# A change to a kernel

A Trainium2 kernel in raw Bass. Each change is traced through the code before it is run; then its result is given, and at the end why.

## The inputs

From the reference program:

~~~python
D_MODEL = 1024
BATCH = 1
SEQ = 256
DEPTH = 2
N_META = 16
LRU_WIDTH = D_MODEL
LRU_HEADS = 4
LRU_BLOCK = LRU_WIDTH // LRU_HEADS
LRU_C = 8.0
CONV_WIDTH = 4
GDN_HEADS = 8
GDN_HEAD_DIM = 128
GDN_WIDTH = GDN_HEADS * GDN_HEAD_DIM
GDN_CHUNK = 64
AB_SPLITS = (LRU_WIDTH, 2 * LRU_WIDTH, 2 * LRU_WIDTH + 3 * GDN_WIDTH,
             2 * LRU_WIDTH + 4 * GDN_WIDTH, 2 * LRU_WIDTH + 4 * GDN_WIDTH + GDN_HEADS)
AB_IN_COLS = 2 * LRU_WIDTH + 4 * GDN_WIDTH + 2 * GDN_HEADS
AB_MIX_WIDTH = LRU_WIDTH + GDN_WIDTH
S5_GROUP = 16
S5_STATE = 64
S5_GROUPS = D_MODEL // S5_GROUP
N_EXPERTS = 64
TOP_K = 8
N_GROUPS = 8
TOPK_GROUPS = 4
EXPERT_FF = 256
SHARED_FF = 256
ROUTED_SCALE = 2.5
ALPHA = (2.0 * DEPTH) ** 0.25
BETA = (8.0 * DEPTH) ** -0.25
N_EVEN = (DEPTH + 1) // 2
N_ODD = DEPTH // 2
LN_EPS = 1e-5
NORM_EPS = 1e-6
kernel_name = 'hybrid_rglru_gdn_s5_moe_deepnorm'
~~~

The reference program's inputs, by name, type and shape:

~~~text
x: float32 [1, 256, 1024]
meta_tokens: float32 [16, 1024]
ab_w_in: float32 [1, 1024, 6160]
ab_conv_w: float32 [1, 4, 1024]
ab_conv_b: float32 [1, 1024]
lru_w_r: float32 [1, 4, 256, 256]
lru_b_r: float32 [1, 1024]
lru_w_i: float32 [1, 4, 256, 256]
lru_b_i: float32 [1, 1024]
lru_lambda: float32 [1, 1024]
gdn_conv_w: float32 [1, 4, 3072]
gdn_a_log: float32 [1, 8]
gdn_dt_bias: float32 [1, 8]
gdn_norm_w: float32 [1, 128]
ab_w_out: float32 [1, 2048, 1024]
s5_lambda_re: float32 [1, 64, 64]
s5_lambda_im: float32 [1, 64, 64]
s5_log_dt: float32 [1, 64]
s5_b_re: float32 [1, 64, 64, 16]
s5_b_im: float32 [1, 64, 64, 16]
s5_c_re: float32 [1, 64, 16, 64]
s5_c_im: float32 [1, 64, 16, 64]
s5_d: float32 [1, 1024]
s5_w_out: float32 [1, 1024, 2048]
moe_w_router: float32 [2, 1024, 64]
moe_router_bias: float32 [2, 64]
moe_w_gate: float32 [2, 64, 1024, 256]
moe_w_up: float32 [2, 64, 1024, 256]
moe_w_down: float32 [2, 64, 256, 1024]
moe_shared_w_gate: float32 [2, 1024, 256]
moe_shared_w_up: float32 [2, 1024, 256]
moe_shared_w_down: float32 [2, 256, 1024]
ln_mix_g: float32 [2, 1024]
ln_mix_b: float32 [2, 1024]
ln_ffn_g: float32 [2, 1024]
ln_ffn_b: float32 [2, 1024]
~~~

## The kernel

This version passes the check below. Parts that the changes do not touch are left out, as marked.

~~~python
import math
from contextlib import ExitStack
import numpy as np
import concourse.bass as bass
from concourse import mybir
ALU = mybir.AluOpType
ACT = mybir.ActivationFunctionType
AX_X = mybir.AxisListType.X
F32 = mybir.dt.float32
I32 = mybir.dt.int32
U32 = mybir.dt.uint32
P = 128
# ... lines 13 to 17 left out
DEPTH = 2
ALPHA = (2.0 * DEPTH) ** 0.25
# ... lines 20 to 62 left out
def assign_slots():
    slots, loads = [0, 1, 2, 3, RING - 1], []
    for i, unit in enumerate(UNITS):
        freed = FREED_ORDER.get(i, tuple(slots[j] for j in unit))
        loads.append(range(len(slots), min(len(slots) + len(freed), E)))
# ... lines 68 to 73 left out
def times_loaded(layer, j, among=range(E)):
    same = [n for n in among if SLOT_OF[n] == SLOT_OF[j]]
    return 16 * (layer * len(same) + same.index(j) + 1)
TILES = ((0, P), (P, P), (2 * P, META))
BLOCK = 512
def first_token(layer):
    return META if layer == DEPTH - 1 else 0
def token_tiles(layer):
    return TILES[:2] if layer == DEPTH - 1 else TILES
LOG1P_TERMS = 9
def view(t, at, *dims):
    flat, names = t[:, at:at + math.prod(dims)], "abcd"[:len(dims)]
    if len(dims) == 1:
        return flat
    return flat.rearrange(f"p ({' '.join(names)}) -> p {' '.join(names)}", **dict(zip(names, dims)))
SLOT = 3 * D * FF // P
GATE_UP_5 = 4 * SLOT
UPPER = GATE_UP_5 + GATE_UP
ROUTE_CONSTS = (("router_w", (DC, E)), ("router_b", (E,)), ("after", (3, T)), ("lower", (GROUPS, GROUPS)),
                ("sort_par", (2 + 2 * E + P,)), ("unit_first", (len(UNITS) + 2,)), ("spread_pos", (2, P)), ("slot_id", (2,)),
                ("tok", (T,)), ("pair_base", (P,)), ("unit_shift", (len(UNITS),)))
CONST_FLOATS = 5 * 4 * P
class Chain:
    def __init__(self, eng, sem):
        self.eng, self.sem, self.n = eng, sem, 0
    def done(self, ins):
        ins.then_inc(self.sem, 1)
# ... lines 101 to 117 stand in the diff
    link(v.scalar_tensor_tensor(out=w, in0=w, scalar=2.0, in1=e, op0=ALU.mult, op1=ALU.mult))
    link(v.tensor_tensor(w2, w, w, ALU.mult))
    link(v.tensor_scalar(out, w2, log1p_coef(LOG1P_TERMS), None, ALU.mult))
def log1p_coef(k):
    return 1.0 / ((2 * k + 1) * 4 ** k)
def log1p_terms(v, link, out, w2, ks):
    for k in ks:
        link(v.scalar_tensor_tensor(out=out, in0=out, scalar=log1p_coef(k), in1=w2, op0=ALU.add, op1=ALU.mult))
def log1p_end(v, link, out, w):
    link(v.scalar_tensor_tensor(out=out, in0=out, scalar=1.0, in1=w, op0=ALU.add, op1=ALU.mult))
def in_projection(nc, k, ctx, mem):
    place = lambda n: n if n < 4 else n + 1
    N, SLOTS_IN = len(IN_ORDER), 8
    spread_at = (36, 37, 39, 40, 42, 43, 45, 46)
    conv_at = [n for n, m in enumerate(IN_ORDER) if m < 24 or 32 <= m < 40]
    conv_w, conv_b, w_bd = mem["conv_w"], mem["conv_b"], mem["w_bd"]
# ... lines 134 to 140 stand in the diff
        sq = inner.enter_context(nc.sbuf_tensor("qk_squares", [P, 2, T], F32))
        nrm = inner.enter_context(nc.sbuf_tensor("qk_norms", [P, 2, T], F32))
        small = inner.enter_context(nc.sbuf_tensor("decay_scratch", [BD_ROWS, 5, T], F32))
        l8 = inner.enter_context(nc.sbuf_tensor("lam_scratch", [P, 4, DC], F32))
        ea = inner.enter_context(nc.sbuf_tensor("exp_a_log", [BD_ROWS, 1], F32))
        decay_rows = slice(DECAY_ROW, BD_ROWS)
        s0, s1, s2, s3 = (small[decay_rows, i, :] for i in range(4))
        beta, G, c8, eps = mem["beta_G"][0:HEADS], mem["beta_G"][decay_rows], mem["c8"], mem["eps"]
        logit, keys, gb, kb_o, sel8 = bd[decay_rows], qkv[:, 0:DC, :], mem["gb"], mem["kb_o"], mem["sel8"]
        decayed, s_bc, s_gb, s_kb = sem("decays_done"), sem("bcast_ready"), sem("g_rows_done"), sem("kb_done")
        squared, summed, rooted, normed = sem("qk_squared"), sem("qk_summed"), sem("qk_rooted"), sem("qk_normed")
        decay_in, decay_exp, act_step = sem("decay_in"), sem("decay_exp"), sem("inproj_act_step")
        loaded, h_loaded = sem("inproj_loaded"), [sem(f"h_pair{i}_loaded") for i in range(4)]
        first_w = [sem("first_w_in_low_ready"), sem("first_w_in_high_ready")]
        w_ready = [sem(f"w_in_slot{j}_ready") for j in range(SLOTS_IN)]
        started = sem("conv_started")
        proj_done, evacuated, pads_zero = sem("proj_done"), sem("proj_evacuated"), sem("pads_zero")
        conv_done, conv_step, silu_done = sem("conv_done"), sem("conv_step"), sem("silu_done")
        lam_loaded, angles, sines = sem("s5_lam_loaded"), sem("s5_angles"), sem("s5_sines")
        s5_step, prep_step, coefs = sem("s5_coef_step"), sem("s5_prep_step"), sem("s5_coefs_done")
        powers, turned, moved = sem("s5_powers_done"), sem("s5_coefs_turned"), sem("s5_coefs_moved")
        kept, spread, raw_loaded = sem("s5_coefs_kept"), sem("s5_coefs_spread"), sem("s5_raw_loaded")
        smem = dict(mem)
        for name, shape, dt in (("lam", [P, 3, S5_TILES], F32), ("par", [P, 15, S5_TILES], F32),
                                ("int", [P, S5_TILES], I32), ("coef", [P, 4, S5_TILES], F32),
                                ("cfp", [P, STEP, 2, S5_TILES], F32)):
            smem[f"s5_{name}"] = inner.enter_context(nc.sbuf_tensor(f"s5_{name}", shape, dt))
# ... lines 168 to 181 left out
        with nc.Block(no_gpsimd_drain=True) as block:
            @block.sync
            def _(sp):
# ... lines 185 to 205 left out
                for name in ("cd", "bs", "br"):
                    sp.dma_start(smem[f"s5_{name}"][:], k[f"s5_{name}"]).then_inc(raw_loaded, 16)
# ... lines 208 to 397 left out
                        step.done(dve.scalar_tensor_tensor(out=dst, in0=src[:, j:j + T], scalar=w(j), in1=dst,
                                                           op0=ALU.mult, op1=ALU.add))
                    dve.scalar_tensor_tensor(out=dst, in0=src[:, 3:3 + T], scalar=w(3), in1=dst,
                                             op0=ALU.mult, op1=ALU.add).then_inc(conv_done, 1)
                    if n == 4:
                        dve.wait_ge(evacuated, 5)
                        dve.tensor_scalar(s0, logit, hp[decay_rows, 1:2], None, ALU.add).then_inc(decay_in, 1)
                    if n % 2 == 0 and 8 <= n <= 20:
                        head_decays(n)
                    if n == 24:
                        unit_decays()
                    if n - 1 in spread_at:
                        h = spread_at.index(n - 1)
                        dve.wait_ge(s_bc, 2 * h + 2)
                        dve.tensor_tensor(kb_o[:, h, :], keys[:, h, :], row_ps[h % 2][1][:, 0:T], ALU.mult).then_inc(s_kb, 1)
                    if n % 2 == 0 and 6 <= n < 38:
                        i = n // 2 - 3
                        dve.wait_ge(rooted, i + 1)
                        link(dve.reciprocal(nrm[:, i % 2, :], nrm[:, i % 2, :]))
                        dve.tensor_tensor(qkv[:, i, :], qkv[:, i, :], nrm[:, i % 2, :], ALU.mult).then_inc(normed, 1)
def group_mixers(nc, k, ctx, mem):
    qkv, xa, y, ring = mem["qkv"], mem["xa"], mem["y"], mem["dense"]
    ident, ident2, offmask, causal = mem["ident"], mem["ident2"], mem["offmask"], mem["causal"]
    keys, queries, values = qkv[:, 0:8, :], qkv[:, 8:16, :], qkv[:, 16:24, :]
    gb, kb = mem["gb"], mem["kb_o"]
# ... lines 423 to 429 stand in the diff
        gates = view(upper, 6 * DC * T, 2 * DC, T)
        kdec = view(upper, 8 * DC * T, 3, HEADS * P)
        vbeta = view(upper, 8 * DC * T + 3 * HEADS * P, 3, HEADS * P)
        lru_t, lru_sq = xa, kb
        LT = view(mem["route_consts"], 0, 5, 4, P)
        X = view(upper, GATE_UP_5 - DC * P, 4, 4, HALF)
        Y = view(upper, GATE_UP_5, 4, 4, P)
        QK = view(upper, GATE_UP_5 + 2 * DC * P, 4, 4, P)
        near, Yn = (sb(n, [P, 4, 4, HALF]) for n in ("L_near", "Y_near"))
        far = sb("L_far", [HALF, 4, 4, HALF])
        X0, Y0, QK0 = (sb(n, [META, HEADS, META]) for n in ("X0", "Y0", "QK0"))
        o_rows = near[:].rearrange("p s h t -> p (s h t)").rearrange("p (i n) -> p i n", i=2)
        o_sq, o_rt = sb("o_sums", [P, 3, HEADS]), sb("o_roots", [P, 3, HEADS])
        pair_mats = LT[:].rearrange("p s h t -> p (s h t)")
        T1 = pair_mats[:, 0:BLOCK].rearrange("p (i n) -> p i n", i=2)
        LTo = pair_mats[:, BLOCK:4 * BLOCK].rearrange("p (i n) -> p i n", i=AHEAD)
        flat_gates = gates[:].rearrange("p c t -> p (c t)")
        r = flat_gates[:, 0:2 * BLOCK].rearrange("p (i n) -> p i n", i=2)
        flat_values = values.rearrange("p h t -> p (h t)")
        S = flat_values[:, 0:HEADS * P].rearrange("p (h d) -> p h d", h=HEADS)
        vn = flat_values[:, HEADS * P:HEADS * P + 2 * BLOCK].rearrange("p (i n) -> p i n", i=2)
        junk = Yn[:].rearrange("p s h t -> p (s h t)")[:, 0:P]
        colg, colb, kd, egl, nbeg = (sb(n, [P, 3, HEADS]) for n in ("colg", "colb", "kd", "egl", "nbeg"))
        c8, hT, norm_w = mem["c8"], mem["hT"], mem["norm_w"]
        beta, G = mem["beta_G"][0:HEADS], mem["beta_G"][DECAY_ROW:BD_ROWS]
# ... lines 455 to 1045 left out
    w_gu, _ = shared_weights(mem)
# ... lines 1047 to 1050 left out
    _, w_dn = shared_weights(mem)
# ... lines 1052 to 1060 left out
def load_first_experts(sp, k, mem, layer, js=range(FIXED)):
# ... lines 1062 to 1065 left out
def layer_norm(mem, sem, sb):
# ... lines 1067 to 1073 left out
            pe.wait_ge(squared, c + 1)
            mm = pe.matmul(sqs[:, 0:T], ones[:], sq[:, c, :], start=(c == 0), stop=(c == DC - 1))
        mm.then_inc(sq_summed, 1)
    def scalar(act):
        for c in range(DC):
            act.wait_ge(centred, c + 1)
            act.activation(sq[:, c, :], hN[:, c, :], ACT.Square).then_inc(squared, 1)
        act.wait_ge(sq_summed, 1)
        act.activation(rstd[:], sqs[:, 0:T], ACT.Ln, scale=1.0 / D, bias=eps[:, 2:3]).then_inc(logged, 1)
        act.wait_ge(logged, 1)
        act.activation(rstd[:], rstd[:], ACT.Exp, scale=-0.5).then_inc(rooted, 1)
        for c in range(DC):
            gain, shift = (ln[:, (2 + i) * DC + c:(2 + i) * DC + c + 1] for i in range(2))
            act.wait_ge(scaled, c + 1)
            act.activation(hN[:, c, :], hN[:, c, :], ACT.Identity, scale=gain, bias=shift).then_inc(out, 1)
    def vector(dve):
        dve.tensor_scalar(mean[:], sums[:, 0:T], 1.0 / D, None, ALU.mult).then_inc(meaned, 1)
        dve.wait_ge(meaned, 1)
        for c in range(DC):
            dve.tensor_tensor(hN[:, c, :], acc[:, c, :], mean[:], ALU.subtract).then_inc(centred, 1)
        dve.wait_ge(rooted, 1)
        for c in range(DC):
            dve.tensor_tensor(hN[:, c, :], hN[:, c, :], rstd[:], ALU.mult).then_inc(scaled, 1)
    return dict(tensor=tensor, scalar=scalar, vector=vector, out=out)
def rows_of(t, n):
# ... lines 1099 to 1105 stand in the diff
    for name in ("xg_zero", "going", "unit_selected", "rows_broadcast", "gates_in", "scatter_ready", "index_summed",
                 "index_ready"):
        ex[name] = sem(name)
    ex["gathered"] = [sem("gathered_even"), sem("gathered_odd")]
    ex["sh_gu"], ex["sh_act"], ex["sh_mul"] = sem("sh_gate_up"), sem("sh_silu"), sem("sh_gated")
    if layer == DEPTH - 1:
        mem["gate_up_5"] = sb("gate_up_5", [P, GATE_UP])
    return ex
def halves_ahead(layer):
    return 1 if layer == DEPTH - 1 else FC
def shared_half(pe, mem, ex, hN, bank, j, cs=range(DC)):
    q, m = divmod(j, FC)
    W, w_gu = hN.shape[-1], shared_weights(mem)[0]
    for c in cs:
        mm = pe.matmul(bank[:, 0:W], w_gu[:, c, q * FF + m * P:q * FF + (m + 1) * P], hN[:, c, :],
                       start=(c == 0), stop=(c == DC - 1))
    if cs[-1] == DC - 1:
        mm.then_inc(ex["sh_gu"], 1)
def shared_silu(act, mem, ex, banks, m, W):
    act.wait_ge(ex["sh_gu"], m + 1)
    act.activation(mem["shared_act"][:, m, 0:W], banks[m][:, 0:W], ACT.Silu).then_inc(ex["sh_act"], 1)
def shared_gate(dve, mem, ex, banks, m, W):
    dve.wait_ge(ex["sh_act"], m + 1)
    dve.wait_ge(ex["sh_gu"], FC + m + 1)
    held = mem["shared_act"][:, m, 0:W]
    dve.tensor_tensor(held, held, banks[FC + m][:, 0:W], ALU.mult).then_inc(ex["sh_mul"], 1)
# ... lines 1132 to 1143 left out
    if i >= 2:
        act.wait_ge(ex["scatter_ready"], i - 1)
    act.copy(ex["gsb"][:, i % 2], banks[1][:, 0:W]).then_inc(ex["gates_in"], 1)
def place_unit(dve, mem, ex, i, banks, W):
    dve.wait_ge(ex["gates_in"], i + 1)
    mine = mem["slot_id"][:, is_wide(i):is_wide(i) + 1]
    dve.scalar_tensor_tensor(out=ex["sg"][:, i % 4, :], in0=banks[0][:, 0:W], scalar=mine, in1=ex["gsb"][:, i % 2],
                             op0=ALU.is_equal, op1=ALU.mult).then_inc(ex["scatter_ready"], 1)
    if i > 0:
        dve.wait_ge(ex["index_ready"], i)
    dve.scalar_tensor_tensor(out=ex["hit"][:], in0=banks[0][:, 0:W], scalar=mine, in1=mem["tok"][:, 0:W],
                             op0=ALU.is_equal, op1=ALU.mult, accum_out=ex["idf"][:]).then_inc(ex["index_summed"], 1)
    dve.wait_ge(ex["index_summed"], i + 1)
    if i >= 4:
        dve.wait_ge(ex["gathered"][i % 2], 16 * ((i - 4) // 2 + 1))
    dve.tensor_scalar_add(ex["idx"][:, i % 4, :], ex["idf"][:], OUTSIDE).then_inc(ex["index_ready"], 1)
def gather(pool, mem, ex, i):
    pool.wait_ge(ex["index_ready"], i + 1)
    pool.sem_inc(ex["going"], 1)
    pool.indirect_dma_start(
        out=ex["xg"][:, i % 2, :], out_offset=None, in_=mem["rows_dram"],
        in_offset=bass.IndirectOffsetOnAxis(ap=ex["idx"][:, i % 4, :], axis=0),
        bounds_check=T - 1, oob_is_err=False).then_inc(ex["gathered"][i % 2], 16)
def norm_and_route(nc, k, mem, layer, ex):
    first, tiles = first_token(layer), token_tiles(layer)
# ... lines 1169 to 1175 stand in the diff
        row_ps = [bank[b] for b in (1, 2, 3, 7, 1, 2)]
        sh_ps = [bank[b] for b in (6, 4, 5, 3)]
        spread_ps = ((bank[1], bank[2]), (bank[7], bank[0]))
        key_ps, sort_ps = bank[5], bank[3]
        sq, mean, rstd = mem["acc"][:, :, 0:W], sb("mean", [P, W]), sb("rstd", [P, W])
        rows = rows_of(mem["acc"], 2)
        tail = sb("rows_tail", [META, D]) if NT > 2 else None
        row_tile = lambda tt: rows[:, tt, :] if tt < 2 else tail[:]
        wr, rb, after, lower = (mem[n] for n in ("router_w", "router_b", "after", "lower"))
        wg = sb("wg", [P, DC, E]) if layer == DEPTH - 1 else view(mem["gate_up_5"], 0, DC, E)
        lgT = sb("logits", [E, W]) if layer == DEPTH - 1 else mem["gate_up_5"][0:E, DC * E:DC * E + W]
        bias = sb("logit_bias", [E, 1])
        bi, mb, mr = (sb(n, [P, NT, E]) for n in ("bi", "mb", "mr"))
        sg2 = sb("sel_gates", [P, NT, 2, E])
        sel, gt = sg2[:, :, 0, :], sg2[:, :, 1, :]
        m8 = sb("m8", [P, NT * GROUPS, 8])
        gs, rk, gm = (sb(n, [P, NT, GROUPS]) for n in ("gs", "rk", "gm"))
        cmp, eq = sb("cmp", [P, NT * GROUPS, GROUPS]), sb("eq", [P, NT * GROUPS, GROUPS])
        t8, ws = sb("t8", [P, NT, 8]), sb("ws", [P, NT])
        maskT = sb("maskT", [E, W])
        cm, key, rank, extra = (sb(n, [E, 1]) for n in ("cm", "key", "rank", "extra"))
        keys, above, at_rank = (sb(n, [E, E]) for n in ("keys", "above", "at_rank"))
        row, rank2 = sb("row", [1, E]), sb("rank2", [P, 1])
        sort = mem["sort_par"]
        key_off, number, ranks, twice, extras = (sort[:, a:b] for a, b in (
# ... lines 1201 to 1210 left out
        keyed, spread, placed_by, sorted_, maxed = (sem(n) for n in (
            "keys_ready", "keys_spread", "ranks_ready", "sorted", "count_ready"))
        warmed, ordered = sem("table_held"), sem("order_ready")
# ... lines 1214 to 1398 left out
                dve.wait_ge(spread, 1)
                dve.scalar_tensor_tensor(out=above[:], in0=key_ps[0:E, 0:E], scalar=key[:, 0:1], in1=ones[0:E, 0:E],
                                         op0=ALU.is_gt, op1=ALU.mult, accum_out=rank[:]).then_inc(placed_by, 1)
                dve.wait_ge(placed_by, 1)
                dve.tensor_scalar(at_rank[:], ranks, rank[:, 0:1], None, ALU.is_equal).then_inc(placed_by, 1)
                place_unit(dve, mem, ex, 1, spread_ps[1], W)
                link(dve.tensor_scalar(extra[:], rank[:], PAIR_RANKS - 0.5, float(SLOTS // 2), ALU.is_gt, ALU.mult))
                dve.wait_ge(sorted_, 1)
                dve.tensor_copy(mem["order"][:], sort_ps[0:1, 0:E]).then_inc(ordered, 1)
                link(dve.tensor_copy(rank2[:], sort_ps[:, 2 * E:2 * E + 1]))
                dve.tensor_scalar(mem["unit_shift"][:], mem["unit_first"][:, 0:len(UNITS)], rank2[:, 0:1], None, ALU.add)
                link(dve.tensor_tensor(row[:], sort_ps[0:1, E:2 * E], extras[0:1], ALU.add))
                link(dve.tensor_reduce(rank2[0:1], row[:], AX_X, ALU.max))
                dve.tensor_copy(mem["count"][:], rank2[0:1]).then_inc(maxed, 1)
                dve.wait_ge(ex["rows_broadcast"], 2)
                link(dve.scalar_tensor_tensor(out=pg[0:E, 0:W], in0=maskT[:], scalar=extra[:, 0:1], in1=pg[0:E, 0:W],
                                              op0=ALU.mult, op1=ALU.add))
                for m in range(ahead - FC):
                    shared_gate(dve, mem, ex, sh_ps, m, W)
def experts(nc, k, mem, layer, ex, out=None):
    acc, ident, pg = mem["acc"], mem["ident"], mem["pg"]
    shift, xg, sg = mem["unit_shift"], ex["xg"], ex["sg"]
    gate_in, idf_ok, gathered = ex["gates_in"], ex["index_summed"], ex["gathered"]
    first, last, N = first_token(layer), layer == DEPTH - 1, len(UNITS)
    W = T - first
# ... lines 1424 to 1430 stand in the diff
        cb = bank[6:] + [y0b, y1b]
        xgT = sb("xgT", [P, 2, DC, P])
        sl, ac, aT, ys = sb("sl", [P, FF]), sb("ac", [P, FF]), sb("aT", [P, FC, P]), view(mem["route_consts"], 0, D)
        gu_ready, dn_ready = mem["gate_up_ready"], mem["down_ready"]
        sh_dn, sh_out = sem("sh_down"), sem("sh_out")
        hN, shared_act = mem["hT"][:, :, first:], mem["shared_act"][:, :, 0:W]
        _, sh_down_w = shared_weights(mem)
        stored = mem["rows_stored"]
        turned, ev0, ev1 = sem("turned"), sem("turned_in_a"), sem("turned_in_b")
        gu_low, dn_low = sem("gate_up_low"), sem("down_low")
        gu, sil, mul, at, ate = sem("gate_up"), sem("silu"), sem("gated_act"), sem("act_turned"), sem("act_in")
        dn, ye0, ye1, cmm, addd = sem("down"), sem("y_in_a"), sem("y_in_b"), sem("combined"), sem("added")
        summed = sem("columns_summed")
        sh_ps, ahead = (None, bank[7], y0b, y1b), halves_ahead(layer)
        spread_to = lambda i: (y0b, y1b) if i < AHEAD else (t0b, t1b)
        def piece(m):
            return slice(m % 2 * P, (m % 2 + 1) * P), m % 2, m // 2, slice(m // 2 * BLOCK, (m // 2 + 1) * BLOCK)
        rounds = more_rounds(k, mem, layer, sem, (addd, PIECES * N), PIECES, piece, dict(
            bank=bank, xg=xg, xgT=xgT, selw=ex["selw"], basew=ex["selw"][:, 1, :], gsb=ex["gsb"], hit=ex["hit"], sg=sg,
            idf=ex["idf"], idx=ex["idx"], sl=sl, ac=ac,
            aT=aT, ys=ys, gu_w=lambda e: gate_up_weights(mem, e), dn_w=lambda e: down_weights(mem, e)))
        parts = sb("row_sums", [P, 4]) if last else None
        final = final_norm(k, mem, sem, out, total, out_rows, parts, xg, xgT, addd, PIECES * N) if last else None
        with nc.Block(no_gpsimd_drain=not last) as block:
            @block.sync
# ... lines 1456 to 1735 left out
def final_norm(k, mem, sem, out, total, out_rows, parts, xg, xgT, addd, done):
# ... lines 1737 to 1785 left out
    return dict(loads=loads, sync=sync, hold_root=hold_root, scalar=scalar, vector=vector)
def more_rounds(k, mem, layer, sem, main, PIECES, piece, buf):
# ... lines 1788 to 1791 left out
    W, last = T - first_token(layer), layer == DEPTH - 1
# ... lines 1793 to 1801 left out
    def over_items(eng, longest, item, new_round=None, at_end=None):
        with eng.If(longest > SLOTS):
# ... lines 1804 to 1812 left out
            if at_end:
                at_end()
# ... lines 1815 to 1830 left out
    def tensor(pe, longest, summed):
# ... lines 1832 to 1879 left out
        over_items(pe, longest, item, at_end=None if last else sums_again)
    def scalar(act, longest, at_end=None):
# ... lines 1882 to 1892 left out
        over_items(act, longest, item, at_end=at_end)
# ... lines 1894 to 1930 left out
    return dict(longest=longest, sync=sync, pool=pool, tensor=tensor, scalar=scalar, vector=vector)
# ... lines 1932 to 1986 left out
def s5_powers(pool, link, mem, done):
    par, pw, cfp, coef, rho = (mem[f"s5_{n}"] for n in ("par", "pw", "cfp", "coef", "rho"))
# ... lines 1989 to 2003 left out
def s5_output_weights(pool, link, k, mem):
    J = S5_TILES
    pw, coef, cd, bs, out = (mem[f"s5_{n}"] for n in ("pw", "coef", "cd", "bs", "out"))
# ... lines 2007 to 2063 left out
    link(pool.memset(cosT[:, :, 0:1], 1.0))
    link(pool.memset(sinT[:, :, 0:1], 0.0))
    twice(par[:, 4, :], par[:, 5, :], par[:, 4, :], par[:, 5, :])
    twice(cosT[:, :, 1], sinT[:, :, 1], par[:, 4, :], par[:, 5, :])
    m = 1
    while 2 * m < STEPS:
        twice(cosT[:, :, 2 * m], sinT[:, :, 2 * m], cosT[:, :, m], sinT[:, :, m])
        m *= 2
        n = min(m, STEPS - m) - 1
        if n:
            ca, sa = (table[:, :, q, m].unsqueeze(2).broadcast_to([P, J, n]) for q in range(2))
            ci, si = (table[:, :, q, 1:1 + n] for q in range(2))
            co, so = (table[:, :, q, m + 1:m + 1 + n] for q in range(2))
            t = scratch[:].rearrange("p i n -> p (i n)")[:, 0:J * n].rearrange("p (j n) -> p j n", j=J)
            link(pool.tensor_tensor(t, si, sa, ALU.mult))
            link(pool.tensor_tensor(co, ci, ca, ALU.mult))
            link(pool.tensor_tensor(co, co, t, ALU.subtract))
            link(pool.tensor_tensor(t, ci, sa, ALU.mult))
            link(pool.tensor_tensor(so, si, ca, ALU.mult))
            link(pool.tensor_tensor(so, so, t, ALU.add))
    pool.dma_start(k["s5_table_dram"], table[:]).then_inc(mem["turns_stored"], 16)
def s5_buffers(ctx, nc, mem):
    sb = lambda name, shape: ctx.enter_context(nc.sbuf_tensor(f"s5_{name}", shape, F32))
    J = S5_TILES
    mem["s5"] = {"cw": sb("cw", [P, STEP, J, 2, QUAD]),
                 "wb": sb("wb", [P, STEP, 2, DC, P]), "turns": sb("turns", [P, J, 2, STEPS]),
# ... lines 2090 to 2098 stand in the diff
    near = near_weights(mem)
    for i, src in enumerate((k["s5_cb_dram"], k["s5_c0"], k["s5_cw_dram"][0], k["s5_cw_dram"][1])):
        sp.dma_start(near[:, i], src).then_inc(mem["near_loaded"], 16)
def load_s5(sp, k, mem):
    s5 = mem["s5"]
    half = S5_TILES // 2
    sp.dma_start(s5["cw"][:, 2], k["s5_cw_dram"][2]).then_inc(s5["third_loaded"], 16)
    sp.dma_start(s5["eye"][:], k["s5_eye"]).then_inc(s5["d_loaded"], 16)
    sp.dma_start(mem["s5_d"][:], k["s5_d"]).then_inc(s5["d_loaded"], 16)
    sp.wait_ge(mem["wb_stored"], 16 * 16)
    halves = lambda t, i: t.rearrange("p l q (h a) m -> p h (l q) (a m)", h=2)[:, i]
    sp.dma_start(halves(s5["wb"][:], 0), halves(k["s5_wb_dram"], 0)).then_inc(s5["wb_low"], 16)
    sp.dma_start(s5["turns"][:, 0:half], k["s5_table_dram"][:, 0:half]).then_inc(s5["turns_low"], 16)
    for i in (0, 1, 3):
        sp.dma_start(s5["cw"][:, i], k["s5_cw_dram"][i]).then_inc(s5["far_loaded"], 16)
    sp.dma_start(halves(s5["wb"][:], 1), halves(k["s5_wb_dram"], 1)).then_inc(s5["wb_high"], 16)
    sp.dma_start(s5["turns"][:, half:], k["s5_table_dram"][:, half:]).then_inc(s5["turns_high"], 16)
def s5_near_terms(pe, mem, late):
    s5, held = mem["s5"], near_weights(mem)
    pe.wait_ge(mem["near_loaded"], 64)
    if late:
        pe.wait_ge(s5["third_loaded"], 16)
    last = (STEP - 1) * QUAD
    for a in range(DC):
        for q in range(2):
            for b in range(4):
                j = 4 * a + b
                out = s5["near"][:].rearrange("p i n -> p (i n)")[QUAD * b:QUAD * (b + 1), a * P:(a + 1) * P]
                if late:
                    mm = pe.matmul(out[:, last:], held[:, 0, j, q, :], s5["cw"][:, 2, j, q, :],
                                   start=(q == 0), stop=(q == 1))
                else:
                    mm = pe.matmul(out[:, 0:last].rearrange("p (i n) -> p i n", i=STEP - 1), held[:, 0, j, q, :],
                                   held[:, 1:STEP, j, q, :], start=(q == 0), stop=(q == 1))
    if late:
        mm.then_inc(s5["near_ready"], 1)
def s5_skip_terms(pool, mem):
    s5 = mem["s5"]
    pool.memset(s5["rho"][:, :, 0], 0.0).then_inc(s5["rho_ready"], 1)
    pool.tensor_copy(s5["rho"][:, :, 1:], mem["s5_rho"][:].unsqueeze(2).broadcast_to([P, S5_TILES, STEPS - 1])).then_inc(
        s5["rho_ready"], 1)
    pool.wait_ge(s5["d_loaded"], 32)
    pool.tensor_tensor(s5["skip"][:], s5["eye"][:].unsqueeze(1).broadcast_to([P, DC, QUAD]),
                       mem["s5_d"][:].unsqueeze(2).broadcast_to([P, DC, QUAD]), ALU.mult).then_inc(s5["skip_ready"], 1)
def s5_mixer(nc, k, mem, ex, buffers):
    hT, ring = mem["hT"], mem["dense"]
    with ExitStack() as outer:
        first = first_token(DEPTH - 1)
# ... lines 2147 to 2157 stand in the diff
            R = 2
            x_ps = mem["psum"][:, 0:4]
            y_ps = [mem["bank"][4 + b][:, 0:T].rearrange("p (n l) -> p n l", l=STEP) for b in range(R)]
            near = sb("near_sb", [P, DC, STEP, QUAD])
            quads = lambda name: sb(name, [P, R, 2, 4, STEPS])
            by_cos, by_sin, z, z_cos, z_sin, state = (quads(n) for n in (
                "in_by_cos", "in_by_sin", "z", "z_by_cos", "z_by_sin", "state"))
            kept, xs, spun, joined, scanned = sem("near_kept"), sem("inputs"), sem("in_spun"), sem("in_joined"), sem("scanned")
            back, stated, yy, gel = sem("z_spun"), sem("states"), sem("y"), sem("gelu")
            hq = hT[:].rearrange("p a (n l) -> p a n l", l=STEP)
            cos_of = lambda a: turns[:, 4 * a:4 * a + 4, 0, :].unsqueeze(1).broadcast_to([P, 2, 4, STEPS])
            sin_of = lambda a: turns[:, 4 * a:4 * a + 4, 1, :].unsqueeze(1).broadcast_to([P, 2, 4, STEPS])
            flat = lambda v: v.rearrange("p b n -> p (b n)")
            x_all = x_ps[:, :, 0:2 * STEPS].rearrange("p b (q n) -> p q b n", q=2)
            norm = layer_norm(mem, sem, sb)
            value_bank = lambda m: mem["bank"][6 + m][:, 0:W]
            with nc.Block(no_gpsimd_drain=True) as block:
                @block.gpsimd
                def _(pool):
                    s5_skip_terms(pool, mem)
                @block.sync
                def _(sp):
                    load_s5(sp, k, mem)
                    sp.wait_ge(s5["near_ready"], 1)
                    for b in range(2):
                        sp.dma_start(ring[:, b], w_out[:, :, b * BLOCK:(b + 1) * BLOCK]).then_inc(w_ready[b], 16)
                @block.tensor
                def _(pe):
                    def inputs(a):
                        pe.wait_ge(norm["out"], a + 1)
                        pe.wait_ge(s5["wb_low"] if a < DC // 2 else s5["wb_high"], 16)
# ... lines 2189 to 2226 left out
                    for a in range(DC):
# ... lines 2228 to 2230 left out
                        if a == 1:
                            pe.wait_ge(s5["far_loaded"], 48)
# ... lines 2233 to 2248 left out
                def _(dve):
                    norm["vector"](dve)
                    dve.wait_ge(s5["near_ready"], 1)
                    dve.wait_ge(s5["skip_ready"], 1)
                    terms = s5["near"][:].rearrange("p i n -> p (i n)").rearrange("p (a i n) -> p a i n", a=DC, i=STEP)
                    dve.tensor_tensor(near[:, :, 0, :], terms[:, :, 0, :], s5["skip"][:], ALU.add).then_inc(kept, 1)
                    dve.tensor_copy(near[:, :, 1:, :], terms[:, :, 1:, :]).then_inc(kept, 1)
                    dve.wait_ge(s5["rho_ready"], 2)
                    def spin(a):
                        if a % (DC // 2) == 0:
                            dve.wait_ge(s5["turns_low"] if a == 0 else s5["turns_high"], 16)
# ... lines 2260 to 2290 left out
        with ExitStack() as inner:
            sem = glu
            mem["experts"] = ex.enter_context(nc.sbuf_tensor("experts1", [P, 4, 3 * D * FF // P], F32))
            ps, sums = mem["bank"][0:4], mem["bank"][4]
            val = inner.enter_context(nc.sbuf_tensor("glu_val", [P, DC, W], F32))
            sig = inner.enter_context(nc.sbuf_tensor("glu_sig", [P, 2, W], F32))
# ... lines 2297 to 2335 left out
                            act.activation(sig[:, m % 2, :], product(m), ACT.Sigmoid).then_inc(taken, 1)
                @block.vector
                def _(dve):
                    for m in range(DC):
                        dve.wait_ge(taken, DC + m + 1)
                        dve.tensor_tensor(val[:, m, :], val[:, m, :], sig[:, m % 2, :], ALU.mult).then_inc(mul, 1)
                        dve.wait_ge(mul, m + 1)
                        dve.scalar_tensor_tensor(out=hN[:, m, :], in0=hN[:, m, :], scalar=ALPHA, in1=val[:, m, :],
                                                 op0=ALU.mult, op1=ALU.add).then_inc(added, 1)
def trunk(nc, k, out, phases=4):
    with ExitStack() as ctx:
        sb = lambda name, shape, dt=F32: ctx.enter_context(nc.sbuf_tensor(name, shape, dt))
        sem = lambda name: ctx.enter_context(nc.semaphore(name))
        mem = {
            "hT": sb("hT", [P, DC, T]), "dense": sb("dense_ring", [P, 2, DC, BLOCK]),
            "ident": sb("ident", [P, P]), "ones": sb("ones", [P, P]), "eps": sb("eps", [P, 3]),
            "ln_par": sb("ln_par", [P, 8 * DC]), "s5_d": sb("s5_d", [P, DC]),
            "s5_rho": sb("s5_rho", [P, S5_TILES]),
            "consts_loaded": sem("consts_loaded"), "rows_stored": sem("rows_stored"), "expert_consts": sem("expert_consts_loaded"),
            "router_loaded": sem("router_loaded"), "shared_gate_up_ready": sem("shared_gate_up_ready"),
            "shared_down_ready": sem("shared_down_ready"),
            "cw_stored": sem("s5_weights_stored"),
            "turns_stored": sem("s5_turns_stored"), "wb_stored": sem("s5_inputs_spread"), "near_loaded": sem("s5_near_loaded"),
            "fed_stored": [sem("s5_inputs_even_stored"), sem("s5_inputs_odd_stored")], "rows_dram": k["rows_dram"],
            "gate_up_ready": [sem(f"gate_up_{slot}_ready") for slot in range(RING)],
            "down_ready": [sem(f"down_{slot}_ready") for slot in range(RING)],
# ... lines 2362 to 2367 stand in the diff
        with nc.Block(no_gpsimd_drain=True) as block:
            @block.vector
            def _(dve):
                dve.memset(mem["ones"][:], 1.0).then_inc(ones_set, 1)
        early = ctx.enter_context(ExitStack())
        low = mem["route_consts"] = ctx.enter_context(nc.sbuf_tensor("route_consts", [P, CONST_FLOATS], F32, side="right"))
        upper = mem["upper"] = early.enter_context(nc.sbuf_tensor("upper", [P, UPPER], F32, side="right"))
        for i, (name, dims) in enumerate(ROUTE_CONSTS):
            mem[name] = view(low, sum(math.prod(d) for _, d in ROUTE_CONSTS[:i]), *dims)
        mem["sort_par"] = mem["sort_par"][0:E]
        mem["experts"], mem["gate_up_5"] = view(upper, 0, 4, SLOT), upper[:, GATE_UP_5:]
        with ExitStack() as mix:
            msb = lambda name, shape, dt=F32: mix.enter_context(nc.sbuf_tensor(name, shape, dt))
            mem |= {
                "qkv": view(upper, 0, 24, T), "xa": view(upper, 3 * DC * T, DC, T), "y": msb("y", [P, 2 * DC, T]),
                "bd": msb("bd", [BD_ROWS, T]), "gb": view(upper, 4 * DC * T, HEADS, T),
                "kb_o": view(upper, 5 * DC * T, HEADS, T),
                "ident2": msb("ident2", [P, HALF]), "conv_w": msb("conv_w", [P, 32, CONV]), "conv_b": msb("conv_b", [P, DC]),
                "w_bd": msb("w_bd", [P, DC, DECAY_ROW + HEADS]), "offmask": msb("offmask", [P, LEVELS, HALF]),
                "causal": msb("causal", [P, P]), "sel8": msb("sel8", [BD_ROWS, HEADS, P]), "lru_b": msb("lru_b", [P, 16]),
                "lru_lam": msb("lru_lam", [P, DC]), "head_par": msb("head_par", [BD_ROWS, 2]),
                "norm_w": msb("norm_w", [P, 1]), "beta_G": msb("beta_G", [BD_ROWS, T]), "c8": msb("c8", [P, DC]),
                "lru_w_ready": mix.enter_context(nc.semaphore("lru_w_ready")),
            }
            in_projection(nc, k, mix, mem)
# ... lines 2393 to 2398 left out
        ex = ctx.enter_context(ExitStack())
        def moe(layer):
            with ExitStack() as held:
                exchange = expert_exchange(nc, mem, layer, held)
                norm_and_route(nc, k, mem, layer, exchange)
                experts(nc, k, mem, layer, exchange, out)
# ... lines 2405 to 2407 left out
        buffers = ctx.enter_context(ExitStack())
# ... lines 2409 to 2438 left out
        "after": (t[None, None, :] > tile_tok[:, :, None]).astype(f),
# ... lines 2440 to 2448 left out
def layout(a):
# ... lines 2450 to 2474 left out
    for layer in range(DEPTH):
# ... lines 2476 to 2480 left out
    r["ln_out"] = np.stack([turned(a["ln_ffn_g"][DEPTH - 1]), a["ln_ffn_b"][DEPTH - 1]])
    r["router_w"] = a["moe_w_router"].reshape(DEPTH, DC, P, E).transpose(0, 2, 1, 3)
    r["router_b"] = a["moe_router_bias"]
    rows = lambda w: w.reshape(DEPTH, E, P, DC, FF)
    r["moe_gate_up"] = np.concatenate([rows(a["moe_w_gate"]), rows(a["moe_w_up"])], axis=-1).reshape(DEPTH, E, P, GATE_UP)
    r["moe_down"] = last_turned(a["moe_w_down"]).reshape(DEPTH, E, FC, P, D).transpose(0, 1, 3, 2, 4).reshape(DEPTH, E, P, FC * D)
# ... lines 2487 to 2491 left out
    for name in ("re", "im"):
# ... lines 2493 to 2496 left out
        c0.append(cw.reshape(P, S5_TILES, QUAD))
        b, c = a[f"s5_b_{name}"][0], a[f"s5_c_{name}"][0]
        bs.append(b.reshape(S5_TILES, P, 16).transpose(1, 0, 2))
        br.append(b.reshape(DC, 4, 2, STATES, 16).transpose(1, 2, 4, 0, 3).reshape(P, DC, STATES))
        cd.append(c.reshape(S5_TILES, 2, 16, STATES).transpose(1, 3, 0, 2).reshape(P, S5_TILES, 16))
# ... lines 2502 to 2522 left out
~~~

## The check

Each version is built for the chip and then run in the instruction-level simulator with its race detector on. The run must end, and the outputs must be finite and agree with the reference within bounds. A version can fail by a data race, a semaphore race, a deadlock, NaN or inf, wrong values, a read of memory that it has not written, or a refusal by the build. The simulator fills memory that was never written with NaN and refuses most reads of bytes that still belong to an earlier tile.

## Change 1, to the kernel above

~~~diff
--- before.py
+++ after.py
@@ -101,17 +101,23 @@
         self.n += 1
         self.eng.wait_ge(self.sem, self.n)
 class Signals:
-    def __init__(self, nc, prefix=""):
-        self.nc, self.prefix, self.held = nc, prefix, []
+    def __init__(self, nc, numbers, prefix="", at_end=False):
+        self.nc, self.numbers, self.prefix, self.held, self.at_end = nc, numbers, prefix, [], at_end
     def __enter__(self):
         return self
     def __call__(self, name):
-        self.held.append(self.nc.alloc_semaphore(self.prefix + name))
+        self.held.append(self.nc.alloc_semaphore(self.prefix + name, num=self.numbers[len(self.held)]))
         return self.held[-1]
     def __exit__(self, *failed):
         if not failed[0]:
             self.nc.clear_and_free_semaphores(self.held)
-            self.nc.all_engine_barrier()
+            if self.at_end:
+                self.nc.all_engine_barrier()
+ODD_STAGE, EVEN_STAGE, EXCHANGE, PROJECTION = 45, 52, 13, 8
+def stage_numbers(nc):
+    free = sorted(nc.free_semaphores)[-(ODD_STAGE + EVEN_STAGE + EXCHANGE):]
+    odd, even, both = free[:ODD_STAGE], free[ODD_STAGE:-EXCHANGE], free[-EXCHANGE:]
+    return dict(odd=odd, even=even, exchange=both, projection=odd[-PROJECTION:])
 def log1p_start(v, link, out, e, w, w2):
     link(v.tensor_scalar_add(w, e, 2.0))
     link(v.reciprocal(w, w))
@@ -134,7 +140,7 @@
     qkv, xa, y, bd = mem["qkv"], mem["xa"], mem["y"], mem["bd"]
     hT, ring, ones = mem["hT"], mem["dense"], mem["ones"]
     with ExitStack() as inner:
-        sem = inner.enter_context(Signals(nc))
+        sem = inner.enter_context(Signals(nc, mem["numbers"]["odd"]))
         upper, low = mem["upper"], mem["route_consts"]
         cin = view(low, 2 * DC * STATES + STEP * 2 * S5_TILES, 4, T + CONV - 1)
         ps, sums = mem["bank"][0:4], mem["bank"][4:6]
@@ -423,7 +429,7 @@
     JOIN, AHEAD = LEVELS, 6
     SETS = [(1, 0, 4), (1, 4, 4), (2, 0, 4), (2, 4, 4), (0, 0, 8)]
     with ExitStack() as inner:
-        sem = inner.enter_context(Signals(nc))
+        sem = inner.enter_context(Signals(nc, mem["numbers"]["even"]))
         sb = lambda name, shape: inner.enter_context(nc.sbuf_tensor(name, shape, F32))
         bank = mem["bank"]
         upper = mem["upper"]
@@ -1099,7 +1105,7 @@
     return t[:].rearrange("p c t -> p (c t)")[:, 0:n * D].rearrange("p (t d) -> p t d", t=n)
 def expert_exchange(nc, mem, layer, held):
     W = T - first_token(layer)
-    sem = held.enter_context(Signals(nc, f"x{layer}_"))
+    sem = held.enter_context(Signals(nc, mem["numbers"]["exchange"], f"x{layer}_", layer == DEPTH - 1))
     sb = lambda name, shape, dt=F32: held.enter_context(nc.sbuf_tensor(f"x{layer}_{name}", shape, dt))
     ex = {"xg": sb("xg", [P, 2, D]), "selw": sb("selw", [P, AHEAD, P]), "gsb": sb("gsb", [P, 2, W]), "hit": sb("hit", [P, W]),
           "sg": sb("sg", [P, 4, W]), "idf": sb("idf", [P, 1]), "idx": sb("idx", [P, 4, 1], I32)}
@@ -1169,7 +1175,7 @@
     W, NT = T - first, len(tiles)
     hN, ident, pg, ones, ln, eps = mem["hT"][:, :, first:], mem["ident"], mem["pg"], mem["ones"], mem["ln_par"], mem["eps"]
     with ExitStack() as inner:
-        sem = inner.enter_context(Signals(nc, f"r{layer}_"))
+        sem = inner.enter_context(Signals(nc, mem["numbers"]["odd"], f"r{layer}_"))
         sb = lambda name, shape, dt=F32: inner.enter_context(nc.sbuf_tensor(f"r{layer}_{name}", shape, dt))
         bank = mem["bank"]
         sums, sqs, lg_ps, bias_ps, sc_ps, rank_ps, both_ps = (bank[b] for b in (4, 5, 6, 7, 0, 5, 3))
@@ -1424,7 +1430,7 @@
     PIECES = 2 * FC if last else DC
     total, out_rows = rows_of(mem["acc"], 2), rows_of(mem["hT"], 2)
     with ExitStack() as inner:
-        sem = inner.enter_context(Signals(nc, f"e{layer}_"))
+        sem = inner.enter_context(Signals(nc, mem["numbers"]["even"], f"e{layer}_", layer == DEPTH - 1))
         sb = lambda name, shape, dt=F32: inner.enter_context(nc.sbuf_tensor(f"e{layer}_{name}", shape, dt))
         bank = mem["bank"]
         t0b, t1b, gub, atb, y0b, y1b = bank[:6]
@@ -2090,9 +2096,7 @@
                  "rho": sb("rho_steps", [P, J, STEPS]), "skip": sb("skip", [P, DC, QUAD]),
                  "eye": sb("eye", [P, QUAD]),
                  "near": mem["psum"][:, 6:8]}
-    mem["s5"] |= {n: ctx.enter_context(nc.semaphore(f"s5_{n}")) for n in (
-        "third_loaded", "d_loaded", "wb_low", "wb_high", "turns_low", "turns_high", "far_loaded",
-        "near_ready", "skip_ready", "rho_ready")}
+    mem["s5"] |= mem["s5_signals"]
 def near_weights(mem):
     return mem["dense"][:].rearrange("p i c n -> p (i c n)").rearrange("p (x j q s) -> p x j q s", x=4, j=S5_TILES, q=2)
 def load_near(sp, k, mem):
@@ -2147,11 +2151,11 @@
         W, FS = T - first, first // STEP
         hN = hT[:, :, first:]
         yT = mem["acc"][:, :, 0:W]
-        glu = outer.enter_context(Signals(nc, "glu_"))
+        glu = outer.enter_context(Signals(nc, mem["numbers"]["projection"], "glu_"))
         w_ready = [glu("w_even"), glu("w_odd")]
         w_out = k["s5_w_out"].rearrange("(c p) n -> p c n", p=P)
         with ExitStack() as inner:
-            sem = inner.enter_context(Signals(nc, "s5_"))
+            sem = inner.enter_context(Signals(nc, mem["numbers"]["odd"], "s5_"))
             sb = lambda name, shape, dt=F32: inner.enter_context(nc.sbuf_tensor(f"s5_{name}", shape, dt))
             s5 = mem["s5"]
             cw, wb, rho, turns = s5["cw"], s5["wb"], s5["rho"], s5["turns"]
@@ -2362,6 +2366,10 @@
             "gate_up_low_ready": [sem(f"gate_up_low_{slot}_ready") for slot in range(RING)],
             "down_low_ready": [sem(f"down_low_{slot}_ready") for slot in range(FIXED)],
         }
+        mem["s5_signals"] = {n: sem(f"s5_{n}") for n in (
+            "third_loaded", "d_loaded", "wb_low", "wb_high", "turns_low", "turns_high", "far_loaded",
+            "near_ready", "skip_ready", "rho_ready")}
+        mem["numbers"] = stage_numbers(nc)
         mem["psum"] = ctx.enter_context(nc.psum_tensor("banks", [P, 8, BLOCK], F32))
         mem["bank"] = [mem["psum"][:, b] for b in range(8)]
         ones_set = sem("ones_set")
~~~

### Trace

1. Hunks in order.
- `Signals` takes a list of numbers. The k-th name takes `numbers[k]`, and `__exit__` clears and frees but runs `all_engine_barrier()` only if `at_end`.
- `stage_numbers` cuts the top 110 free numbers into odd (45), even (52) and exchange (13). `projection` is the last 8 of odd.
- `in_projection` takes odd and `group_mixers` takes even.
- `expert_exchange` takes exchange, and `at_end` holds in layer 1.
- `norm_and_route` takes odd. `experts` takes even, and `at_end` holds in layer 1.
- `s5_buffers` reads `mem["s5_signals"]` instead of making ten semaphores.
- `s5_mixer` takes projection for `glu` and odd for the inner stage.
- `trunk` makes the ten s5 semaphores and `mem["numbers"]` early.
No tile, PSUM bank, shape or access pattern changes.

2. Are the number lists long enough? In `in_projection` the printed names count as follows.
- `decayed`, `s_bc`, `s_gb`, `s_kb` make 4, and the qk four make 8.
- `decay_in`, `decay_exp`, `act_step` make 11, `loaded` 12 and `h_loaded` 16.
- `first_w` makes 18, `w_ready` 26 and `started` 27.
- `proj_done`, `evacuated`, `pads_zero` make 30, and the conv/silu three make 33.
- The lam/angles/sines three make 36, `s5_step`, `prep_step`, `coefs` 39, `powers`, `turned`, `moved` 42, and `kept`, `spread`, `raw_loaded` 45.
The last index is 44, inside `ODD_STAGE = 45`. The exchange has eight looped names, two `gathered` and three `sh_`, which is 13 and the last index is 12. Both fit exactly.

3. Does `experts` fit in 52? The printed names are these.
- `sh_dn`, `sh_out`, `turned`, `ev0`, `ev1`, `gu_low`, `dn_low` make 7.
- `gu` to `ate` make 12, `dn` to `addd` make 17, and `summed` makes 18.
`more_rounds` and `final_norm` take the rest from the same `sem` in unprinted lines. The list of `group_mixers` is unprinted as well. Nothing printed exceeds 52.

4. Can two live holders claim one number? Live together are the exchange with route, and the exchange with experts. These slices are disjoint by construction.
In `s5_mixer`, `glu` holds odd[37:45] while the inner stage takes odd[0:]. The inner names are `kept`, `xs`, `spun`, `joined`, `scanned`, `back`, `stated`, `yy`, `gel`, which is 9. `layer_norm` uses about eight more: `squared`, `sq_summed`, `centred`, `logged`, `rooted`, `scaled`, `meaned` and `out`. About 17 is well below 37, so the inner stage stops before index 37.
`glu` shows `w_even`, `w_odd`, `taken`, `mul`, `added`. The rest of its list is not printed, against a room of 8.

5. Can a semaphore made after the reservation take a reserved number? `ones_set` and `lru_w_ready` are allocated after `mem["numbers"]` without a number. The reserved ones are the highest 110 in `sorted(nc.free_semaphores)`.
The allocator's choice is not visible. If it hands out low numbers first, the persistent group sits low. That group is about a dozen single semaphores, two `fed_stored`, the ring lists and ten s5 ones. Space likely remains between it and the top 110. The early move of the ten s5 semaphores takes them out of the reservation altogether. This leaves a residual build risk and shows no failure.

6. Does a clear race with the next stage, now that the barrier after it is gone? Take `in_projection` to `group_mixers`. The clear of odd follows the end of the stage's Block, so no wait of the stage remains if the block end joins the engines. Nothing printed shows that join. The passing code depended on it equally, because its barrier stood after the clear and so did not protect earlier waits.
The following stage increments only even numbers and semaphores of `trunk`. A late clear of odd touches none of them.

7. When is odd reused? The next owner is `norm_and_route` of layer 0. Between them runs the Block of `group_mixers`. The clearing engine issues the clear before it enters that Block, and every engine meets at that Block's end. So clear, then block-end join, then first odd increment is an ordered chain.
Even has the same shape. It is cleared after `group_mixers`, the route Block of layer 0 intervenes, and then `experts` of layer 0 uses it.

8. The later stages follow.
- Odd from route 0 is cleared, then the `experts` 0 Block runs, then the s5 inner stage and `glu` use odd.
- The `w_ready` semaphores, used by `sp.dma_start(ring[:, b], ...)` in the s5 inner Block, are projection numbers. Their last clear was before `experts` 0, so that chain holds too.
- The s5 inner stage clears odd[0:17]. The glu Block uses odd[37:45], so the two are disjoint. Route 1 then reuses odd[0:] after the glu Block.
- Even from `experts` 0 passes the s5, glu and route 1 Blocks before `experts` 1.
- Exchange 0 is cleared at the end of moe 0. Exchange 1 starts after the s5 and glu Blocks.

9. One adjacent pair shares a list: `glu` clears odd[37:45] and route 1 comes directly after. Does route reach index 37? Seven of its names are printed: `keyed`, `spread`, `placed_by`, `sorted_`, `maxed`, `warmed`, `ordered`. `layer_norm` style names add about eight. The declarations in lines 1201 to 1210 are left out. A collision needs more than 37 names in total, thus over thirty there. That is possible in ten lines and not shown. If it happened, the clear after glu could meet an increment of route, which would be a semaphore race. This is the weakest place.

10. Did the dropped barrier also order memory? Stage tensors are freed and their bytes reused by the next stage. All Blocks but that of `experts` 1 carry `no_gpsimd_drain=True`, so Pool work there needs its own waits. In the s5 inner Block the last Pool writes increment `rho_ready` and `skip_ready`, and Vector waits for 2 and 1. The `turns_stored` DMA signals a trunk semaphore, which no stage clears. Gathers signal `gathered`, which belongs to the exchange and outlives the route stage. No printed Pool access is left hanging on the removed barrier. `unit_shift` is written on Vector without a semaphore in route, and the Vector side of the Block end is unchanged.

11. The final stage: `experts` 1 and exchange 1 clear with `at_end` true, so engines join after those clears. Route 1's clear precedes both.

12. Weighing: the alternation leaves a whole Block between each clear and the next use of the number, wherever the printed lines let it be counted. The riskiest new access is route 1 reusing odd after glu, guarded by `projection=odd[-PROJECTION:]` if route has at most 37 names. A pass is forecast, with a semaphore race there as the leading alternative and a build refusal over numbers behind it.

Verdict before the run: it passes the check (chance of passing: 75 in 100).

### Result

The version passed the check. It also gave the right result on a Trainium2 chip.

## Why change 1 passed

A near version failed with a semaphore race:

~~~text
SemaphoreRace: SP (I-1997) increments semaphore 138:w_out_b_lru_ready from 0 to 16 but is not ordered after Pool (I-1993), which cleared it: on hardware the increment may land before that and be discarded.
~~~

From that version to this one (the hunks that bear on the fault; 3 others are left out):

~~~diff
--- before.py
+++ after.py
@@ -102,14 +102,21 @@
         self.eng.wait_ge(self.sem, self.n)
 class Signals:
-    def __init__(self, nc, prefix=""):
-        self.nc, self.prefix, self.held = nc, prefix, []
+    def __init__(self, nc, numbers, prefix="", at_end=False):
+        self.nc, self.numbers, self.prefix, self.held, self.at_end = nc, numbers, prefix, [], at_end
     def __enter__(self):
         return self
     def __call__(self, name):
-        self.held.append(self.nc.alloc_semaphore(self.prefix + name))
+        self.held.append(self.nc.alloc_semaphore(self.prefix + name, num=self.numbers[len(self.held)]))
         return self.held[-1]
     def __exit__(self, *failed):
         if not failed[0]:
             self.nc.clear_and_free_semaphores(self.held)
+            if self.at_end:
+                self.nc.all_engine_barrier()
+ODD_STAGE, EVEN_STAGE, EXCHANGE, PROJECTION = 45, 52, 13, 8
+def stage_numbers(nc):
+    free = sorted(nc.free_semaphores)[-(ODD_STAGE + EVEN_STAGE + EXCHANGE):]
+    odd, even, both = free[:ODD_STAGE], free[ODD_STAGE:-EXCHANGE], free[-EXCHANGE:]
+    return dict(odd=odd, even=even, exchange=both, projection=odd[-PROJECTION:])
 def log1p_start(v, link, out, e, w, w2):
     link(v.tensor_scalar_add(w, e, 2.0))
@@ -134,5 +141,5 @@
     hT, ring, ones = mem["hT"], mem["dense"], mem["ones"]
     with ExitStack() as inner:
-        sem = inner.enter_context(Signals(nc))
+        sem = inner.enter_context(Signals(nc, mem["numbers"]["odd"]))
         upper, low = mem["upper"], mem["route_consts"]
         cin = view(low, 2 * DC * STATES + STEP * 2 * S5_TILES, 4, T + CONV - 1)
@@ -423,5 +430,5 @@
     SETS = [(1, 0, 4), (1, 4, 4), (2, 0, 4), (2, 4, 4), (0, 0, 8)]
     with ExitStack() as inner:
-        sem = inner.enter_context(Signals(nc))
+        sem = inner.enter_context(Signals(nc, mem["numbers"]["even"]))
         sb = lambda name, shape: inner.enter_context(nc.sbuf_tensor(name, shape, F32))
         bank = mem["bank"]
@@ -1169,5 +1176,5 @@
     hN, ident, pg, ones, ln, eps = mem["hT"][:, :, first:], mem["ident"], mem["pg"], mem["ones"], mem["ln_par"], mem["eps"]
     with ExitStack() as inner:
-        sem = inner.enter_context(Signals(nc, f"r{layer}_"))
+        sem = inner.enter_context(Signals(nc, mem["numbers"]["odd"], f"r{layer}_"))
         sb = lambda name, shape, dt=F32: inner.enter_context(nc.sbuf_tensor(f"r{layer}_{name}", shape, dt))
         bank = mem["bank"]
@@ -2147,9 +2152,9 @@
         hN = hT[:, :, first:]
         yT = mem["acc"][:, :, 0:W]
-        glu = outer.enter_context(Signals(nc, "glu_"))
+        glu = outer.enter_context(Signals(nc, mem["numbers"]["projection"], "glu_"))
         w_ready = [glu("w_even"), glu("w_odd")]
         w_out = k["s5_w_out"].rearrange("(c p) n -> p c n", p=P)
         with ExitStack() as inner:
-            sem = inner.enter_context(Signals(nc, "s5_"))
+            sem = inner.enter_context(Signals(nc, mem["numbers"]["odd"], "s5_"))
             sb = lambda name, shape, dt=F32: inner.enter_context(nc.sbuf_tensor(f"s5_{name}", shape, dt))
             s5 = mem["s5"]
@@ -2362,4 +2367,8 @@
             "down_low_ready": [sem(f"down_low_{slot}_ready") for slot in range(FIXED)],
         }
+        mem["s5_signals"] = {n: sem(f"s5_{n}") for n in (
+            "third_loaded", "d_loaded", "wb_low", "wb_high", "turns_low", "turns_high", "far_loaded",
+            "near_ready", "skip_ready", "rho_ready")}
+        mem["numbers"] = stage_numbers(nc)
         mem["psum"] = ctx.enter_context(nc.psum_tensor("banks", [P, 8, BLOCK], F32))
         mem["bank"] = [mem["psum"][:, b] for b in range(8)]
~~~

The easiest break is a semaphore cleared at the end of one stage and raised at the start of the next. `__exit__` calls `clear_and_free_semaphores` and, except with `at_end`, no longer runs `all_engine_barrier()`. In the near version numbers came from `alloc_semaphore(self.prefix + name)`, so a freed number could return at once. Its message shows that: SP raises 138, `w_out_b_lru_ready`, from 0 to 16, unordered after the clear by Pool, and "the increment may land before that and be discarded". The name has no prefix, so the pair is likely the clear ending `in_projection` and a load in `group_mixers`.

Here `num=self.numbers[len(self.held)]` fixes the number: `in_projection` uses odd, `group_mixers` even, and `stage_numbers` makes these disjoint. Odd returns in `norm_and_route`, after the whole Block of `group_mixers`; the clear precedes that Block on the clearing engine, and the Block's end joins the engines (likely; the builder's code is not printed). `glu` and `norm_and_route` of layer 1 adjoin with both on odd; `projection=odd[-PROJECTION:]` separates them while route holds at most 37 names. In the kernel before the change, the unconditional barrier after each clear gave the order.

The rule, from the message: an increment by the next stage that raises a semaphore must be ordered after the clear of that semaphore. The chip run also gave the right result.

The trace in hindsight. Step 7 decided it: "clear, then block-end join, then first odd increment is an ordered chain". Recounted: 45 names in `in_projection`, 13 in the exchange, 18 printed in `experts`, 9 in the inner stage of `s5_mixer`, 45+52+13 = 110. Steps 6 and 7 rested on the join at a Block's end, which the printed code does not show. Step 3 left the lists of `more_rounds`, `final_norm` and `group_mixers` open, steps 4 and 8 estimated `layer_norm` at about eight, step 5 guessed the allocator, and step 9 lacked the route declarations. The pass settles that the lists fit their numbers, that unnumbered semaphores took no number in a harmful way, and that the checker met no clear of `glu` unordered with route.

To carry over. When a change drops the barrier after a semaphore clear, list for each number the stage that clears it and the next that raises it, and look for a join of the engines after the clear and before that first increment; count the names where two adjacent stages share one list.
